# A change to a kernel

A Trainium2 kernel in Tile for eight cores. Each change is traced through the code before it is run; then its result is given, and at the end why.

## The inputs

From the reference program:

~~~python
D_MODEL = 1024
BATCH = 1
SEQ = 256
DEPTH = 2
N_BRANCH = 4
D_BRANCH = 256
S5_GROUP = 16
S5_GROUPS = D_BRANCH // S5_GROUP
S5_STATE = 64
HEAD_DIM = 64
FOX_HEADS = D_BRANCH // HEAD_DIM
SB_HEADS = D_BRANCH // HEAD_DIM
Q_BLOCK = 128
CONV_WIDTH = 31
D_FF = 2816
N_EXPERTS = 8
TOP_K = 2
D_FF_EXPERT = 2816
N_DENSE = (DEPTH + 1) // 2
N_MOE = DEPTH // 2
EPS = 1e-6
N_S5_IN = D_BRANCH
N_FOX_QKV = 3 * D_BRANCH
N_FOX_F = FOX_HEADS
N_CONV_IN = 2 * D_BRANCH
N_SB_QKV = 3 * D_BRANCH
N_GATES = N_BRANCH * D_MODEL
D_PROJ = N_S5_IN + N_FOX_QKV + N_FOX_F + N_CONV_IN + N_SB_QKV + N_GATES
SPLIT_POINTS = [N_S5_IN,
                N_S5_IN + N_FOX_QKV,
                N_S5_IN + N_FOX_QKV + N_FOX_F,
                N_S5_IN + N_FOX_QKV + N_FOX_F + N_CONV_IN,
                N_S5_IN + N_FOX_QKV + N_FOX_F + N_CONV_IN + N_SB_QKV]
kernel_name = "hybrid_s5_fox_conformer_stickbreak_moe"
~~~

The reference program's inputs, by name, type and shape, before any split over the cores:

~~~text
x: bfloat16 [1, 256, 1024]
g_mix: bfloat16 [2, 1024]
w_in: bfloat16 [2, 1024, 6404]
b_forget: bfloat16 [2, 4]
fox_q_gain: bfloat16 [2, 64]
fox_k_gain: bfloat16 [2, 64]
sb_q_gain: bfloat16 [2, 64]
sb_k_gain: bfloat16 [2, 64]
s5_lam_re: bfloat16 [2, 16, 64]
s5_lam_im: bfloat16 [2, 16, 64]
s5_log_dt: bfloat16 [2, 16]
s5_b_re: bfloat16 [2, 16, 64, 16]
s5_b_im: bfloat16 [2, 16, 64, 16]
s5_c_re: bfloat16 [2, 16, 16, 64]
s5_c_im: bfloat16 [2, 16, 16, 64]
s5_d: bfloat16 [2, 256]
s5_w_glu: bfloat16 [2, 256, 256]
conv_w: bfloat16 [2, 31, 256]
conv_b: bfloat16 [2, 256]
conv_ln_g: bfloat16 [2, 256]
conv_ln_b: bfloat16 [2, 256]
w_branch: bfloat16 [2, 4, 256, 1024]
w_out: bfloat16 [2, 1024, 1024]
g_ffn: bfloat16 [2, 1024]
ffn_w1: bfloat16 [1, 1024, 2816]
ffn_w3: bfloat16 [1, 1024, 2816]
ffn_w2: bfloat16 [1, 2816, 1024]
router_w: bfloat16 [1, 1024, 8]
router_b: bfloat16 [1, 8]
moe_w1: bfloat16 [1, 8, 1024, 2816]
moe_w3: bfloat16 [1, 8, 1024, 2816]
moe_w2: bfloat16 [1, 8, 2816, 1024]
~~~

## The kernel

This version passes the check below. Parts that the changes do not touch are left out, as marked.

~~~python
import math
import numpy as np
from concourse import mybir
import concourse.bass as bass
F32 = mybir.dt.float32
F16 = mybir.dt.float16
BF = mybir.dt.bfloat16
AF = mybir.ActivationFunctionType
OP = mybir.AluOpType
AX = mybir.AxisListType
C8 = ("core_a", "core_b", "hbm")
RG = [list(range(8))]
EPS = 1e-6
NEG = -1e30
MAGIC = 12582912.0
TWO_PI = 6.283185307179586
GELU_C = 0.7978845608028654
def input_shard_spec():
    return {
        "w_branch": (None, None, None, C8),
        "w_out": (None, None, C8),
        "ffn_w1": (None, None, C8),
# ... lines 23 to 40 left out
    def __init__(self, ap):
        self.ap = ap
    def __getitem__(self, i):
        return self.ap[i]
def kernel(tc, ins, outs):
    nc = tc.nc
    ins = {k: v[:] for k, v in ins.items()}
    V, S, P, T = nc.vector, nc.scalar, nc.gpsimd, nc.tensor
# ... lines 49 to 51 left out
    CAP = 96
    import contextlib
    with contextlib.ExitStack() as st:
# ... lines 55 to 58 left out
        psum = st.enter_context(tc.psum_pool(name="psum", bufs=7))
        psw = st.enter_context(tc.psum_pool(name="psw", bufs=1))
        def ps(shape, dt=F32):
            full = psum.tile([128, 2048 // mybir.dt.size(dt)], dt, name="ps", tag="ps")
            n = 1
            for s in shape[1:]:
                n *= s
            ap = full[0:shape[0], 0:n]
            if len(shape) == 3:
                ap = ap.rearrange("p (a b) -> p a b", a=shape[1])
            if len(shape) == 4:
                ap = ap.rearrange("p (a b c) -> p a b c", a=shape[1], b=shape[2])
            return ap
        TAGS = {"f1": ([128, 256], F32, 6), "f2": ([128, 2, 256], F32, 2), "h1": ([128, 256], F16, 5), "h2": ([128, 2, 256], F16, 8)}
        def tr(shape, dt=F32, tag=None, bufs=None):
            n = 1
            for x in shape[1:]:
                n *= x
            if n in (256, 512) and tag not in ("mse", "RB") and dt in (F32, F16, BF):
                key = ("f" if dt == F32 else "h") + str(n // 256)
                full = tmp.tile([128, n], dt, name=key, tag=key, bufs=TAGS[key][2])
                ap = full[0:shape[0], :]
                if len(shape) == 3:
                    ap = ap.rearrange("p (a b) -> p a b", a=shape[1])
                return AP_(ap)
            return tmp.tile(shape, dt, name=tag or "tr", tag=tag or ("tr%s_%s" % ("x".join(map(str, shape[1:])), mybir.dt.size(dt))), **({"bufs": bufs} if bufs else {}))
        wsrc = const.tile([128, 512], F16, name="wsrc")
        nc.vector.memset(wsrc[:], 0.0)
        wdst = psw.tile([128, 512], F32, name="wdst")
        def warm(n):
            for _ in range(n):
                T.matmul(wdst[:], wsrc[:, 0:128], wsrc[:], start=True, stop=True)
        class Bulk:
            ahead = 2.2
            def __init__(self):
                self.hist, self.queue = [], []
            def cost(self, ap):
                n = 2
                for x in ap.shape:
                    n *= x
                return max(n / 336e3 * (1 if ap.shape[-1] >= 256 else 2), 0.02)
            def dma_start(self, **kw):
                d = nc.sync.dma_start(**kw)
                t = 0.0
                for e, c in reversed(self.hist):
                    t += c
                    if t > self.ahead:
                        self.after(d, e)
                        break
                self.hist.append((d, self.cost(kw["out"])))
                return d
            def after(self, d, e):
                tc.add_manual_dep(d.ins, e.ins.name, mybir.DependencyInfo(mybir.DependencyClass.Sync, mybir.DependencyReason.DATA), reason="pace")
            def pump(self, n, gate=None):
                for kw in self.queue[:n]:
                    d = self.dma_start(**kw)
                    if gate is not None:
                        self.after(d, gate)
                        gate = None
                del self.queue[:n]
        class Later:
            def dma_start(self, **kw):
                bulk.queue.append(kw)
# ... lines 122 to 124 left out
        xtok = act.tile([128, 2, 1024], BF, name="xtok", tag="xk")
# ... lines 126 to 128 left out
        ones = const.tile([128, 128], F32, name="ones")
        V.memset(ones[:], 1.0)
        ident = const.tile([128, 128], F32, name="ident")
        P.affine_select(out=ident[:], in_=ones[:], pattern=[[-1, 128]], compare_op=OP.is_equal, fill=0.0, base=0, channel_multiplier=1)
        identb = const.tile([128, 128], BF, name="identb")
        V.tensor_copy(identb[:], ident[:])
        rowsA = const.tile([16, 128], BF, name="rowsA")
        S.dma_start(out=rowsA[:], in_=ins["g_mix"].rearrange("l (k p) -> (l k) p", p=128))
        rowsB = const.tile([16, 128], BF, name="rowsB")
        V.memset(rowsB[:], 0.0)
        cvn = const.tile([32, 2, 32], BF, name="cvn")
        V.memset(cvn[:], 0.0)
        bfg = const.tile([128, 2], BF, name="bfg")
# ... lines 142 to 146 left out
        pc = const.tile([128, 16], F32, name="pc")
        rowsL = const.tile([4, 128], BF, name="rowsL")
        ldt = const.tile([128, 2], BF, name="ldt")
        P.dma_start(out=rowsL[0:2, :], in_=ins["s5_lam_re"].rearrange("l g p -> l (g p)"))
        P.dma_start(out=rowsL[2:4, :], in_=ins["s5_lam_im"].rearrange("l g p -> l (g p)"))
# ... lines 152 to 154 left out
        bnat = const.tile([128, 2, 2, 16], BF, name="bnat")
        cnat = const.tile([32, 2, 2, 2, 64], BF, name="cnat")
        for a, nm in ((0, "s5_b_re"), (1, "s5_b_im")):
            P.dma_start(out=bnat[:, a, :, :], in_=ins[nm].rearrange("l j p h -> (j p) l h"))
        tvec = const.tile([128, 256], F32, name="tvec")
# ... lines 160 to 164 left out
        P.dma_start(out=rowsB[8:10, 0:32], in_=ins["s5_d"])
        P.dma_start(out=rowsB[10:12, 0:32], in_=ins["conv_b"])
# ... lines 167 to 170 left out
        P.dma_start(out=bfg[96:97, :], in_=ins["b_forget"].rearrange("l h -> h l"), allow_slow_non_contiguous=True)
        P.dma_start(out=pc[:], in_=tab[bass.ds(pid, 1), :].to_broadcast([128, 16]))
        NMO = 12
# ... lines 174 to 177 left out
        def load_up(f, tiles=None, eng=later):
            for i, (lst, src) in enumerate(((mw1, w1src), (mw3, w3src))):
                if tiles is None:
                    t = wts.tile([128, 8, 256], BF, name="mo", tag="mo", bufs=NMO)[:]
                else:
                    t = tiles[i]
                for hk in range(2):
                    eng.dma_start(out=t[:, 4 * hk:4 * hk + 4, :], in_=src[:, 4 * hk:4 * hk + 4, 256 * f:256 * f + 256])
                lst.append(t)
        class Mixed:
            def __init__(self, eng):
                self.eng, self.n, self.big = eng, 0, []
            def dma_start(self, **kw):
                self.eng.dma_start(**kw)
                self.n += 1
                if self.n % 2 == 0 and self.big:
                    self.eng.dma_start(**self.big.pop(0))
            def rest(self):
                for kw in self.big:
                    self.eng.dma_start(**kw)
        class Take:
            def __init__(self, lst):
                self.lst = lst
            def dma_start(self, **kw):
                self.lst.append(kw)
        def load_mix(l, eng):
            w = wts.tile([128, 8, 1024], BF, name="wp%d" % l, tag="A")
            src = ins["w_in"][l].rearrange("(k p) c -> p k c", p=128)
            def ld(dst, base, width):
                return eng.dma_start(out=w[:, :, dst:dst + width], in_=src[:, :, bass.ds(base, width)])
# ... lines 208 to 221 left out
        def load_mix2(l, eng):
            wg = wts.tile([128, 2, 256], BF, name="wg%d" % l, tag="wg")
            wb = wts.tile([128, 4, 128], BF, name="wb%d" % l, tag="wb")
# ... lines 225 to 229 left out
            wa = wts.tile([128, 4, 128], BF, name="wa%d" % l, tag="wa")
            for a, n in ((0, 1), (1, 3)):
                eng.dma_start(out=wa[64 * a:64 * a + 64, :, :], in_=ins["w_branch"][l, n].rearrange("(h p) c -> p h c", p=64))
            wo = wts.tile([128, 8, 128], BF, name="wo%d" % l, tag="wo")
            for hk in (slice(0, 4), slice(4, 8)):
                eng.dma_start(out=wo[:, hk, :], in_=ins["w_out"][l].rearrange("(k p) c -> p k c", p=128)[:, hk])
            wgp = wts.tile([128, 2, 2, 128], BF, name="wgp%d" % l, tag="wgp")
            return (wg, wgp), wb, wa, wo
        xown = act.tile([128, 2, 128], BF, name="xown")
# ... lines 239 to 244 left out
        rowsC = const.tile([24, 128], BF, name="rowsC")
# ... lines 246 to 249 left out
        fw = wts.tile([128, 8704], BF, name="fw", tag="B")
# ... lines 251 to 260 left out
        rwb = const.tile([128, 8, 9], BF, name="rwb")
# ... lines 262 to 264 left out
        rbb = const.tile([128, 9], BF, name="rbb")
# ... lines 266 to 268 left out
        GA = const.tile([128, 16], F32, name="GA")
        V.tensor_copy(GA[:], gp)
        xs = act.tile([128, 256], F32, name="xs0", tag="xs", bufs=2)
        XH = act.tile([128, 8, 256], F16, name="xh0", tag="xtA")
        XL = act.tile([128, 8, 256], F16, name="xl0", tag="mgaA")
        ssq = const.tile([128, 2], F32, name="ssq")
        junk = act.tile([128, 1024], BF, name="junk", tag="x2b")
        mhalf = const.tile([128, 2], F32, name="mhalf")
        V.memset(mhalf[:], -0.5)
        GL = const.tile([128, 4], F32, name="GL")
# ... lines 279 to 287 left out
        def xhs():
            for k in range(8):
                V.tensor_scalar(XH[:, k, :], pts[k // 4][:, k % 4, :], GA[:, k:k + 1], None, OP.mult)
        def xls(ks):
            for k in ks:
                V.scalar_tensor_tensor(XL[:, k, :], pts[k // 4][:, k % 4, :], GA[:, k:k + 1], XH[:, k, :], OP.mult, OP.subtract)
        rs0 = const.tile([128, 2], F32, name="rs0")
        V.tensor_copy(GL[:], gpb0)
        lre, lim = GL[:, 0:2], GL[:, 2:4]
        dt = const.tile([128, 2], F32, name="dt")
        S.activation(dt[:], ldt[:], AF.Exp)
        mag = const.tile([128, 2], F32, name="mag")
        ph = const.tile([128, 2], F32, name="ph")
        t0 = const.tile([128, 12, 2], F32, name="t0")
# ... lines 302 to 306 left out
        phn = const.tile([128, 2], F32, name="phn")
# ... lines 308 to 310 left out
        CT = const.tile([128, 2, 256], F16, name="CT")
        ST = const.tile([128, 2, 2, 256], F16, name="ST")
        CS1 = const.tile([128, 2, 2], F32, name="CS1")
        SC = 6.283185
        pms = [ps([128, 256]), ps([128, 256])]
        RB0 = tr([128, 256], F16, tag="RB")
        mone = const.tile([128, 1], F32, name="mone")
        V.memset(mone[:], -1.0)
        def kcoef(l, V=V):
            L = slice(l, l + 1)
# ... lines 321 to 327 left out
            if V is P:
                P.tensor_tensor(t0[:, 4, L], t0[:, 3, L], mone[:], OP.pow)
            else:
                V.reciprocal(t0[:, 4, L], t0[:, 3, L])
# ... lines 332 to 336 left out
            V.tensor_tensor(t0[:, 6, L], t0[:, 1, L], lim[:, L], OP.mult)
            V.tensor_tensor(t0[:, 5, L], t0[:, 5, L], t0[:, 6, L], OP.subtract)
            V.tensor_tensor(t0[:, 8, L], t0[:, 5, L], t0[:, 4, L], OP.mult)
        hpi = const.tile([128, 1], F32, name="hpi")
        V.memset(hpi[:], 1.5707963)
        ys_ = []
        ca = const.tile([128, 2], F32, name="ca")
        def angle(l):
            y = tr([128, 256], tag="angy")
            V.tensor_scalar(y[:], tvec[:], ph[:, l:l + 1], None, OP.mult)
            n1 = tr([128, 256], tag="angn")
            V.tensor_scalar(n1[:], y[:], MAGIC, None, OP.add)
            V.scalar_tensor_tensor(y[:], n1[:], MAGIC, y[:], OP.subtract, OP.subtract)
            ys_.append(y)
        def small_trig(l):
            y = ys_[l]
            S.activation(CS1[:, 1, l:l + 1], y[:, 1:2], AF.Sin, scale=-SC)
            S.activation(ca[:, l:l + 1], y[:, 1:2], AF.Abs)
            S.activation(CS1[:, 0, l:l + 1], ca[:, l:l + 1], AF.Sin, scale=-SC, bias=hpi[:])
        def big_trig(l):
            y = ys_[l]
            S.activation(ST[:, l, 0, :], y[:], AF.Sin, scale=-SC)
            S.activation(ST[:, l, 1, :], y[:], AF.Sin, scale=SC)
            S.activation(y[:], y[:], AF.Abs)
            S.activation(CT[:, l, :], y[:], AF.Sin, scale=-SC, bias=hpi[:])
# ... lines 362 to 364 left out
        big_trig(0)
        V.tensor_scalar(ssq[:], ssq[:], 1.0 / 1024, EPS, OP.mult, OP.add)
        P.tensor_tensor(rs0[:], ssq[:], mhalf[:], OP.pow)
        angle(1)
        small_trig(1)
        big_trig(1)
        kcoef(0)
        bm = const.tile([128, 32], F32, name="bm")
# ... lines 373 to 376 left out
        onesb = const.tile([128, 128], BF, name="onesb")
        P.memset(onesb[:], 1.0)
        identh = const.tile([128, 128], F16, name="identh")
        P.tensor_copy(identh[:], ident[:])
        blk = const.tile([128, 128], F32, name="blk")
# ... lines 382 to 384 left out
        epsc = const.tile([128, 4], F32, name="epsc")
        P.memset(epsc[:, 0:1], EPS)
        P.memset(epsc[:, 1:2], 1.0)
        rel = const.tile([128, 256], F32, name="rel")
        P.iota(rel[:], pattern=[[1, 256]], base=0, channel_multiplier=-1, allow_small_or_imprecise_dtypes=True)
        i4 = const.tile([128, 32], F32, name="i4")
        for g in range(4):
            P.tensor_copy(i4[32 * g:32 * g + 32, :], ident[0:32, 0:32])
        BB, CC, CW, DD = [], [], [], []
        def s5_consts(l):
            s5_a(l)
            s5_b(l)
        SB = {}
        def s5_a(l, then=None):
            kim = t0[:, 8, l:l + 1]
            bb = const.tile([128, 2, 32], F32, name="bbn%d" % l)
# ... lines 401 to 404 left out
            for j in range(2):
                sl = slice(64 * j, 64 * j + 64)
                V.scalar_tensor_tensor(bb[sl, 0, 16 * j:16 * j + 16], bnat[sl, 0, l, :], t0[sl, 7, l:l + 1], u1[sl, 0, :], OP.mult, OP.subtract)
                V.scalar_tensor_tensor(bb[sl, 1, 16 * j:16 * j + 16], bnat[sl, 1, l, :], t0[sl, 7, l:l + 1], u1[sl, 1, :], OP.mult, OP.add)
            bt = const.tile([32, 2, 128], F16, name="bt%d" % l)
# ... lines 410 to 422 left out
        def s5_b(l):
            pcx, pw = SB[l]
            ct = const.tile([128, 2, 32], F16, name="ct%d" % l)
# ... lines 426 to 428 left out
            dd = const.tile([32, 32], F16, name="dd%d" % l)
            P.tensor_scalar(dd[:], ident[0:32, 0:32], GB[0:32, 8 + l:9 + l], 0.0, OP.mult, OP.add)
            DD.append(dd)
            wc = const.tile([128, 8], F32, name="wc%d" % l)
# ... lines 433 to 437 left out
            cw = const.tile([128, 8, 32], F16, name="cw%d" % l)
            P.tensor_tensor(cw[:], i4[:].unsqueeze(1).to_broadcast([128, 8, 32]), wc[:].unsqueeze(2).to_broadcast([128, 8, 32]), OP.mult)
            CW.append(cw)
        onesln = const.tile([128, 1], F16, name="onesln")
        P.memset(onesln[:], 1.0 / 256)
        oneslnb = const.tile([128, 1], BF, name="oneslnb")
        P.memset(oneslnb[:], 1.0 / 256)
        mfox = const.tile([128, 256], BF, name="mfox")
        msb = const.tile([128, 256], BF, name="msb")
        bfn = const.tile([128, 2], F32, name="bfn")
        V.memset(bfn[64:96, :], 0.0)
        V.tensor_copy(bfn[96:97, :], bfg[96:97, :])
        GB = const.tile([128, 16], F32, name="GB")
        GC = const.tile([128, 24], F32, name="GC")
        rw = const.tile([128, 8, 18], F16, name="rw")
        tri = const.tile([128, 128], F16, name="tri")
        iot = const.tile([128, CAP], F16, name="iot")
        def late_consts():
            kcoef(1, P)
            P.affine_select(out=tri[:], in_=ones[:], pattern=[[1, 128]], compare_op=OP.is_gt, fill=0.0, base=0, channel_multiplier=-1)
            P.iota(iot[:], pattern=[[1, CAP]], base=0, channel_multiplier=0, allow_small_or_imprecise_dtypes=True)
        def late_consts2():
            s5_consts(1)
        def rw_consts():
# ... lines 462 to 470 left out
            V.tensor_tensor(sel[:], rwb[:], gb, OP.mult)
            V.tensor_tensor(rw[:, :, 9:18], sel[:], rw[:, :, 0:9], OP.subtract)
            diag = act.tile([128, 8, 128], F16, name="diag", tag="xn")
            for k in range(8):
# ... lines 475 to 477 left out
        def scale_ffn():
            for k in range(8):
                V.tensor_scalar(fr1[:, k, :], fw1[:, k, :], GC[:, k:k + 1], None, OP.mult)
            for k in range(7):
                V.tensor_scalar(fr3[:, k, :], fw3[:, k, :], GC[:, k:k + 1], None, OP.mult)
        def scale_ffn2():
            for k in range(7, 8):
                V.tensor_scalar(fr3[:, k, :], fw3[:, k, :], GC[:, k:k + 1], None, OP.mult)
        def buf(shape, name, tag, dt=F16):
            return act.tile(shape, dt, name=name, tag=tag)
        G1 = [buf([128, 4, 256], "g1_%d" % l, "g1_%d" % l) for l in range(2)]
        YAG = [buf([128, 8, 128], "yag%d" % l, "yag%d" % l) for l in range(2)]
# ... lines 490 to 492 left out
        sem_i = [0]
        def bcast(cc, out_ap, in_ap, pattern, sem=None, a2a=False):
            if sem is None:
                sem = cc.sems[sem_i[0]]
                sem_i[0] += 1
            return sem, cc.remote_dma_broadcast_einops(out_ap, in_ap, remote_sem=sem, **({"rearrange": pattern} if a2a else {"repeat": pattern}))
        def allgather(cc, o, i, pattern="R p f -> S p R f", a2a=False):
            sem, n = bcast(cc, o, i, pattern, a2a=a2a)
            cc.wait_inc(sem, n, acquire=[o])
        def root(pq, scale, half=F32):
            ln = tr([128, 256], tag="lnt")
            S.activation(ln[:], pq, AF.Ln, scale=scale, bias=epsc[:, 0:1])
            mse = tr([128, 256], tag="mse")
            V.tensor_scalar(mse[:], pq, scale, EPS, OP.mult, OP.add)
            RB = tr([128, 256], half, tag="RB")
            S.activation(RB[:], ln[:], AF.Exp, scale=-0.5)
            return mse, RB
        def root0():
            for i, q in ((0, rs0), (1, ssq)):
                for j in range(2):
                    T.matmul(pms[i][:, 128 * j:128 * j + 128], q[:, j:j + 1].to_broadcast([128, 128]), ident[:], start=True, stop=True)
            V.tensor_copy(RB0[:], pms[0])
            o_ = tr([128, 256], tag="mse")
            S.copy(o_[:], pms[1])
            return o_, RB0
        def early_consts():
            gpb = ps([128, 16], BF)
            T.transpose(gpb, rowsB[:], identb[0:16, 0:16])
            V.tensor_copy(GB[:], gpb)
            V.tensor_scalar(GB[:, 4:6], GB[:, 4:6], 0.125, None, OP.mult)
        def mid_consts():
            gpc = ps([128, 24], BF)
            T.transpose(gpc, rowsC[:], identb[0:24, 0:24])
            V.tensor_copy(GC[:], gpc)
            po = ps([128, 256], BF)
            for j in range(2):
                T.transpose(po[:, 128 * j:128 * j + 128], xown[:, j, :], identb[:])
            V.tensor_copy(xs[:], po)
        def sumsq(XT, then=None):
            x2 = act.tile([128, 8, 256], BF, name="x2", tag="x2b")
            V.tensor_tensor(x2[:, 0:5, :], XT[:, 0:5, :], XT[:, 0:5, :], OP.mult)
            S.activation(x2[:, 5:8, :], XT[:, 5:8, :], AF.Square)
            if then:
                then()
            pq = ps([128, 256])
            for k in range(8):
                T.matmul(pq, onesb[:], x2[:, k, :], start=(k == 0), stop=(k == 7))
            return pq
        def scale_mix(l, W):
            Wf = W[:].bitcast(F16)
            WH = wts.tile([128, 8, 256], F16, name="wh%d" % l, tag="wh")
            WL = wts.tile([128, 8, 256], F16, name="wl%d" % l, tag="wl")
            for k in range(8):
                g = GA[:, 8 * l + k:8 * l + k + 1]
                S.activation(WH[:, k, :], W[:, k, 0:256], AF.Copy, scale=g)
                V.tensor_scalar(Wf[:, k, 384:481], W[:, k, 384:481], g, None, OP.mult)
            def low(ks):
                for k in ks:
                    g = GA[:, 8 * l + k:8 * l + k + 1]
                    V.scalar_tensor_tensor(WL[:, k, :], W[:, k, 0:256], g, WH[:, k, :], OP.mult, OP.subtract)
            return Wf, WH, WL, low
        def mixer(cc, l, xs, X, Wn, Wv, qkt, pqs, M2, ex, fills, hook):
            wg, wb, wa, wo = M2
            fr = slice(96, 97)
            qk = [ps([128, 256]) for _ in range(2)]
            def proj_qk(a, i):
                Wq, Xq = qkt[i]
                for k in range(8):
                    T.matmul(qk[a], Wq[:, k, 128 * a:128 * a + 128], Xq[:, k, :], start=(i == 0 and k == 0), stop=(i == 1 and k == 7))
            pd = ps([97, 256])
            for k in range(8):
                T.matmul(pd, Wn[:, k, 384:481], X[:, k, :], start=(k == 0), stop=(k == 7))
            mse, RB = pqs()
            XN = act.tile([128, 8, 256], F16, name="xn%d" % l, tag="xn")
            if l:
                for k in range(8):
                    P.tensor_scalar(XN[:, k, :], X[:, k, :], GA[:, 8 * l + k:8 * l + k + 1], 0.0, OP.mult, OP.add)
            proj_qk(0, 0)
            proj_qk(1, 0)
# ... lines 572 to 581 left out
            P.memset(us[:, 0:32], 0.0)
            ff = tr([128, 3, 256], tag="ff", bufs=1)
            P.tensor_scalar(ff[fr, 0, :], pn[fr, :], bfn[fr, l:l + 1], -1.0, OP.add, OP.mult)
            XS = XN if l else X
            def xn(hs):
                for h in hs:
                    P.tensor_tensor(XN[:, 2 * h:2 * h + 2, :], XS[:, 2 * h:2 * h + 2, :], RB[:].unsqueeze(1).to_broadcast([128, 2, 256]), OP.mult)
            xn(range(4))
            pbu = ps([128, 2, 256])
            pbs = ps([128, 2, 256])
            for a in range(2):
                T.matmul(pbu[:, a, :], BB[l][:, a, :], u16[:], start=True, stop=True)
            for a in range(2):
                T.matmul(pbs[:, a, :], BB[l][:, 1 - a, :], u16[:], start=True, stop=True)
            tb = tr([64, 256], tag="tb")
            V.tensor_scalar(tb[32:64, :], pn[64:96, :], -40.0, None, OP.max)
            S.activation(tb[32:64, :], tb[32:64, :], AF.Exp, scale=-1.0)
            S.activation(tb[32:64, :], tb[32:64, :], AF.Ln, bias=epsc[32:64, 1:2])
# ... lines 600 to 618 left out
            for a in range(2):
                pbk[a] = ps([128, 256])
                T.matmul(pbk[a], blk[:], nrm[a][:], start=True, stop=True)
            def norm(a):
                s1 = tr([128, 256], tag="s1")
                V.scalar_tensor_tensor(s1[:], mse[:], EPS, pbk[a], OP.mult, OP.add)
                S.activation(s1[:], s1[:], AF.Ln)
                S.activation(s1[:], s1[:], AF.Exp, scale=-0.5)
                nrm[a] = s1
# ... lines 628 to 631 left out
            def scan(a):
                V.tensor_tensor_scan(w[:, a, :], mag[:, l:l + 1].to_broadcast([128, 256]), m1[:, a, :], 0.0, OP.mult, OP.add)
# ... lines 634 to 644 left out
            e1 = act.tile([32, 2, 256], F16, name="e1_%d" % l, tag="e1", bufs=1)
# ... lines 646 to 660 left out
            V.tensor_tensor(pp[:], w[:], cosb, OP.mult)
            S.activation(ff[fr, 1, :], ff[fr, 0, :], AF.Abs)
            S.activation(ff[fr, 1, :], ff[fr, 1, :], AF.Exp, scale=-1.0)
            S.activation(ff[fr, 1, :], ff[fr, 1, :], AF.Ln, bias=epsc[fr, 1:2])
            QQ = tr([128, 128], tag="QQ")
            V.scalar_tensor_tensor(QQ[:], qk[0][:, bass.ds(vpid, 128)], GB[:, 4 + l:5 + l], nrm[0][:, bass.ds(vpid, 128)], OP.mult, OP.mult)
            KK = tr([128, 256], tag="KK")
            V.scalar_tensor_tensor(KK[:], qk[1], GB[:, 6 + l:7 + l], nrm[1][:], OP.mult, OP.mult)
            V.scalar_tensor_tensor(ff[fr, 0, :], ff[fr, 0, :], 0.0, ff[fr, 1, :], OP.max, OP.add)
            y5 = ps([32, 256])
            T.matmul(y5, DD[l][:], u16[:], start=True, stop=False)
            warm(3)
            T.matmul(y5, CC[l][:, 0, :], pq[:, 1, :], start=False, stop=False)
            T.matmul(y5, CC[l][:, 1, :], pq[:, 0, :], start=False, stop=False)
            T.matmul(y5, CC[l][:, 0, :], pp[:, 0, :], start=False, stop=False)
            T.matmul(y5, CC[l][:, 1, :], pp[:, 1, :], start=False, stop=True)
            y2 = tr([32, 256], tag="y2")
            S.activation(y2[:], y5, AF.Square)
            pz = ps([128, 256])
            T.matmul(pz, identb[:], msb[:], start=True, stop=False)
            pf = ps([128, 256])
            T.matmul(pf, identb[:], mfox[:], start=True, stop=False)
            T.matmul(pz, QQ[64:128, :], KK[64:128, :], start=False, stop=True)
            T.matmul(pf, QQ[0:64, :], KK[0:64, :], start=False, stop=False)
            tz = tr([128, 256], tag="tz")
            V.tensor_scalar(tz[:], pz, 40.0, None, OP.min)
            V.tensor_tensor_scan(ff[fr, 2, :], ff[fr, 0, :], ff[fr, 0, :], 0.0, OP.add, OP.bypass)
            V.scalar_tensor_tensor(y2[:], y2[:], 1.0 / 0.044715, y5, OP.add, OP.mult)
            V.tensor_scalar(y2[:], y2[:], -40.0 / (2.0 * GELU_C * 0.044715), None, OP.max)
            vt = act.tile([128, 2, 128], F16, name="vt%d" % l, tag="vt")
            pv = ps([128, 2, 128])
            for j in range(2):
                for k in range(8):
                    T.matmul(pv[:, j, :], XN[:, k, 128 * j:128 * j + 128], Wv[:, k, 256:384], start=(k == 0), stop=(k == 7))
            T.matmul(pf, ones[fr, :], ff[fr, 2, :], start=False, stop=True, tile_position=(96, 0))
            cc.wait_inc(sem6, n6, acquire=[g1[:, 2:4, :]])
            cu = g1[:, 2:4, :]
            c2 = tr([128, 2, 256], BF, tag="c2")
            S.activation(c2[:], cu, AF.Square)
            pst = ps([128, 2, 2])
            for i, src, on in ((0, cu, onesln), (1, c2, oneslnb)):
                for h in range(2):
                    for k in range(2):
                        T.matmul(pst[:, i, h:h + 1], src[:, k, 128 * h:128 * h + 128], on[:], start=(k == 0), stop=(k == 1))
            S.activation(tz[:], tz[:], AF.Exp)
            S.activation(tz[:], tz[:], AF.Ln, bias=epsc[:, 1:2])
            S.activation(tz[:], tz[:], AF.Exp, scale=-1.0)
            nm = tr([128, 1], tag="nm")
            V.tensor_reduce(nm[:], pf, AX.X, OP.max, negate=True)
            pr = tr([128, 256], F16, tag="pr")
            sm = tr([128, 1], tag="sm")
            S.activation(pr[:], pf, AF.Exp, bias=nm[:], accum_out=sm[:])
            S.copy(vt[:], pv)
            tg = act.tile([128, 4, 256], F16, name="tg%d" % l, tag="tg")
            pgs = [None, None]
            def gate(n):
                if n % 2 == 0:
                    pgs[n // 2] = ps([128, 2, 256])
                for k in range(8):
                    T.matmul(pgs[n // 2][:, n % 2, :], Wv[:, k, 512 + 128 * n:640 + 128 * n], XN[:, k, :], start=(k == 0), stop=(k == 7))
            gate(0)
            S.activation(y2[:], y2[:], AF.Exp, scale=-2.0 * GELU_C * 0.044715)
            S.activation(y2[:], y2[:], AF.Ln, bias=epsc[0:32, 1:2])
            S.activation(y2[:], y2[:], AF.Exp, scale=-1.0)
            sta = tr([128, 4, 2], tag="sta")
            stb = tr([128, 2, 2], F16, tag="stb")
            V.tensor_copy(sta[:, 0:2, :], pst)
            V.tensor_tensor(sta[:, 2, :], sta[:, 0, :], sta[:, 0, :], OP.mult)
            V.tensor_tensor(sta[:, 1, :], sta[:, 1, :], sta[:, 2, :], OP.subtract)
            V.tensor_scalar(sta[:, 1, :], sta[:, 1, :], 0.0, EPS, OP.max, OP.add)
            P.tensor_tensor(sta[:, 2, :], sta[:, 1, :], mhalf[:], OP.pow)
            R = tr([128, 257], tag="R", bufs=1)
            P.memset(R[:, 256:257], 1.0)
            V.tensor_tensor_scan(R[:, 255::-1], tz[:, ::-1], tz[:, ::-1], 1.0, OP.mult, OP.bypass)
            V.reciprocal(sm[:], sm[:])
            pr2 = tr([128, 256], F16, tag="pr2")
            V.tensor_scalar(pr2[:], pr[:], sm[:], None, OP.mult)
            V.tensor_copy(stb[:, 0, :], sta[:, 2, :])
            V.scalar_tensor_tensor(stb[:, 1, :], sta[:, 0, :], -1.0, sta[:, 2, :], OP.mult, OP.mult)
            az = tr([128, 256], F16, tag="az")
            V.tensor_tensor(az[:], R[:, 1:257], R[:, 0:256], OP.subtract)
            pab = ps([128, 2, 256])
            for i in range(2):
                for h in range(2):
                    T.matmul(pab[:, i, 128 * h:128 * h + 128], stb[:, i, h:h + 1].to_broadcast([128, 128]), identh[:], start=True, stop=True)
            pabh = tr([128, 2, 256], F16, tag="pabh")
            S.copy(pabh[:], pab)
# ... lines 748 to 750 left out
            for a, src in ((0, pr2), (1, az)):
# ... lines 752 to 755 left out
                V.tensor_copy(sT[:], pT)
                sTs.append(sT)
                if a == 0:
                    d = V.tensor_tensor(e1[:, 0, :], y5, y2[:], OP.mult)
                    hook("s5", d)
                    sem5 = None
                    n5 = 0
                    for j in range(2):
                        sem5, n = bcast(cc, g1[:, j, :], e1[16 * j:16 * j + 16, 0, :], "R p f -> S (R p) f", sem=sem5)
                        n5 += n
            for a in range(2):
                for j in range(2):
                    T.matmul(py[64 * a:64 * a + 64, :], vt[:, j, 64 * a:64 * a + 64], sTs[a][:, j, :], start=(j == 0), stop=(j == 1))
            gate(1)
            cz = tr([128, 2, 256], F16, tag="cz")
            V.tensor_tensor(cz[:], cu, pabh[:, 0, :].unsqueeze(1).to_broadcast([128, 2, 256]), OP.mult)
            ya = act.tile([128, 128], F16, name="ya%d" % l, tag="ya", bufs=1)
# ... lines 773 to 788 left out
            for j in range(2):
                for k in range(2):
                    T.matmul(pgl[:, j, :], wg[:, k, j, :], g1[:, k, :], start=(k == 0), stop=(k == 1))
            gate(2)
            gate(3)
            hook("gates", None)
            tgl = tr([128, 2, 256], F16, tag="tgl")
# ... lines 796 to 801 left out
            pd4 = act.tile([128, 4, 256], F16, name="pd4_%d" % l, tag="pd4")
# ... lines 803 to 817 left out
            mg = act.tile([128, 256], F16, name="mg%d" % l, tag="mg", bufs=1)
# ... lines 819 to 829 left out
        def exch_x(cc, px, sc, xs, nm, XT, fill, hook):
            x2 = act.tile([128, 256], F32, name="xs" + nm, tag="xs", bufs=2)
            xh = act.tile([128, 256], F16, name="xh" + nm, tag="xh", bufs=1)
# ... lines 833 to 849 left out
        def hook0(at, d):
            if at == "s5":
                bulk.pump(2, d)
            if at == "gates":
                L1["W"] = load_mix(1, later)
                bulk.pump(4)
            if at == "mg":
                bulk.pump(3, d)
            if at == "x":
                bulk.pump(7, d)
# ... lines 860 to 866 left out
        def fill_f():
            L1['s'] = scale_mix(1, W1)
        XT1 = XTm0
        hid = act.tile([128, 3, 256], F16, name="hid")
        FN = (128, 128, 96)
        sent = []
        def ffn_mm(j, a, ks=(0, 8)):
            n = FN[j]
            for k in range(*ks):
                T.matmul(pab_[j][0:n, a, :], (fr1, fr3)[a][:, k, 128 * j:128 * j + n], XT1[:, k, :], start=(k == 0), stop=(k == 7))
        pab_ = [ps([128, 2, 256]) for _ in range(3)]
        ffn_mm(0, 0, (0, 5))
        x2 = act.tile([128, 8, 256], BF, name="x2", tag="x2b")
# ... lines 880 to 886 left out
        rt1 = tr([128, 2], tag="rtok3")
        V.tensor_scalar(rt1[:], pss1, 1.0 / 1024, EPS, OP.mult, OP.add)
        rh1 = tr([128, 2], F16, tag="rh1")
        P.tensor_tensor(rh1[:], rt1[:], mhalf[:], OP.pow)
        ffn_mm(0, 1)
        prb = ps([128, 256])
        for j in range(2):
            T.matmul(prb[:, 128 * j:128 * j + 128], rh1[:, j:j + 1].to_broadcast([128, 128]), identh[:], start=True, stop=True)
        RB = tr([128, 256], F16, tag="RB")
        V.tensor_copy(RB[:], prb)
# ... lines 897 to 902 left out
        def hid_a(j):
            n = FN[j]
            abs_[j] = ab = tr([128, 2, 256], F16, tag="ab")
            tas[j] = ta = tr([128, 256], F16, tag="ta")
            V.tensor_tensor(ab[0:n, 0, :], pab_[j][0:n, 0, :], RB[0:n, :], OP.mult)
            S.activation(ta[0:n], ab[0:n, 0, :], AF.Tanh, scale=0.5)
        def hid_b(j):
            n = FN[j]
            V.tensor_tensor(abs_[j][0:n, 1, :], pab_[j][0:n, 1, :], RB[0:n, :], OP.mult)
        def hid_c(j):
            n = FN[j]
            ab, ta = abs_[j], tas[j]
            V.scalar_tensor_tensor(ta[0:n], ta[0:n], 1.0, ab[0:n, 0, :], OP.add, OP.mult)
            d = V.tensor_tensor(hid[0:n, j, :], ta[0:n], ab[0:n, 1, :], OP.mult)
            sent.append(bcast(cc, hga[0:n, j], hid[0:n, j, :], "R p f -> S p R f"))
            return d
# ... lines 919 to 940 left out
        wB = wts.tile([128, 8704], BF, name="wB", tag="B")
        for f in range(2):
            load_up(6 + f, [wB[:, 4096 * f + 2048 * i:4096 * f + 2048 * i + 2048].rearrange("p (k c) -> p k c", k=8) for i in range(2)])
        hmx = act.tile([128, 3 * 8 * 256], F16, name="hmx", tag="hga")
        hm = hmx[:, 0:22 * CAP].rearrange("p (f c) -> p f c", f=22)
        def load_w2(n):
            for i in range(n):
                c, f = len(mw2) // 6, 4 * (len(mw2) % 6)
                if len(mw2) == 0:
                    t = act.tile([128, 4, 512], BF, name="w2a", tag="xtA")[:]
                elif len(mw2) == 1:
                    t = act.tile([128, 4, 512], BF, name="w2b", tag="mgaA")[:]
                elif len(mw2) == 2:
                    t = hmx[:, 4096:6144].bitcast(BF).rearrange("p (f c) -> p f c", f=4)
                else:
                    t = wts.tile([128, 4, 512], BF, name="mo", tag="mo", bufs=NMO)[:]
                for hk in range(0, min(4, 22 - f), 2):
                    later.dma_start(out=t[:, hk:hk + 2, :], in_=w2src[:, f + hk:f + hk + 2, 512 * c:512 * c + 512])
                mw2.append(t)
        def hook1(at, d):
# ... lines 961 to 966 left out
            if at == "gates":
                wA = wts.tile([128, 8192], BF, name="wA", tag="A")
                for f in range(2):
                    load_up(8 + f, [wA[:, 4096 * f + 2048 * i:4096 * f + 2048 * i + 2048].rearrange("p (k c) -> p k c", k=8) for i in range(2)])
                load_up(10, [wts.tile([128, 8, 256], BF, name="up10%d" % i, tag=t)[:] for i, t in enumerate(("wh", "wl"))])
# ... lines 972 to 988 left out
        x2 = act.tile([128, 8, 256], BF, name="x2", tag="x2b")
# ... lines 990 to 994 left out
        rtok = tr([128, 2], tag="rtok3")
        V.tensor_scalar(rtok[:], pss, 1.0 / 1024, EPS, OP.mult, OP.add)
        S.activation(rtok[:], rtok[:], AF.Ln)
        S.activation(rtok[:], rtok[:], AF.Exp, scale=-0.5)
        diag = L1["diag"]
        pts3 = []
        for i in range(4):
            pt = ps([128, 4, 128])
            for k in range(4):
                kk = 4 * (i % 2) + k
                T.matmul(pt[:, k, :], XT3[:, kk, 128 * (i // 2):128 * (i // 2) + 128], diag[:, kk, :], start=True, stop=True)
            pts3.append(pt.rearrange("p k c -> p (k c)"))
        xk3 = act.tile([128, 2, 1024], F16, name="xk3", tag="xk")
# ... lines 1008 to 1014 left out
        for j in range(2):
            V.max(m8[:, j, :], lg[:, j, 0:8])
        l1 = tr([128, 6, 2], tag="l1")
        mask = act.tile([128, 2], F16, name="mask")
        V.tensor_tensor(mask[:], lg[:, :, 8], m8[:, :, 1], OP.is_ge)
        rm = act.tile([128, 2], F32, name="rm")
# ... lines 1021 to 1023 left out
        ppos = ps([128, 2])
        T.matmul(ppos, tri[:], mask[:], start=True, stop=False)
        T.matmul(ppos[:, 1:2], onesb[:], mask[:, 0:1], start=False, stop=True)
        pcnt = ps([128, 1])
        for j in range(2):
            T.matmul(pcnt, onesb[:], mask[:, j:j + 1], start=(j == 0), stop=(j == 1))
        cnt = act.tile([1, 1], mybir.dt.int32, name="cnt")
        pos = act.tile([128, 2], F32, name="pos")
        V.tensor_copy(pos[:], ppos)
        Sr = act.tile([128, 2, CAP], F16, name="Sr")
        for j in range(2):
            V.tensor_scalar(Sr[:, j, :], iot[:], pos[:, j:j + 1], rm[:, j:j + 1], OP.is_equal, OP.mult)
        hg = act.tile([128, 8, CAP], F16, name="hg")
        def gather():
            for kk in range(2):
                pg = ps([128, 4, CAP])
                for k in range(4):
                    for j in range(2):
                        T.matmul(pg[:, k, :], xk3[:, j, 128 * (4 * kk + k):128 * (4 * kk + k) + 128], Sr[:, j, :], start=(j == 0), stop=(j == 1))
                (S.copy if kk else V.tensor_copy)(hg[:, 4 * kk:4 * kk + 4, :], pg)
        gather()
        V.tensor_copy(cnt[:], pcnt[0:1, :])
        V.tensor_tensor(l1[:, 1, :], lg[:, :, 8], m8[:, :, 0], OP.subtract)
        V.tensor_tensor(l1[:, 4, :], m8[:, :, 1], m8[:, :, 0], OP.subtract)
        S.preload_act_table_set("exp_and_others")
        S.activation(l1[:, 1, :], l1[:, 1, :], AF.Exp)
# ... lines 1050 to 1053 left out
        wcomb = act.tile([128, 2], F32, name="wcomb")
        V.scalar_tensor_tensor(wcomb[:], l1[:, 1, :], 0.5, mask[:], OP.mult, OP.mult)
        Sw = act.tile([128, 2, CAP], F16, name="Sw")
        SwT = act.tile([CAP, 2, 128], F16, name="SwT")
        def up(f, ws):
            pab = ps([128, 2, 2, CAP])
            for a, wsrc in enumerate(ws):
                for i in range(2):
                    for k in range(8):
                        T.matmul(pab[:, a, i, :], wsrc[:, k, 128 * i:128 * i + 128], hg[:, k, :], start=(k == 0), stop=(k == 7))
            ta = tr([128, 2, CAP], F16, tag="tam")
            S.activation(ta[:], pab[:, 0], AF.Tanh, scale=0.5)
            V.scalar_tensor_tensor(ta[:], ta[:], 1.0, pab[:, 0], OP.add, OP.mult)
            V.tensor_tensor(hm[:, 2 * f:2 * f + 2, :], ta[:], pab[:, 1], OP.mult)
# ... lines 1068 to 1082 left out
        posp = act.tile([128, 2], F32, name="posp")
        V.tensor_copy(posp[:], pos[:])
        ysum = act.tile([CAP, 1024], F32, name="ysum", tag="xn")
        def more_tokens():
            V.tensor_scalar(posp[:], posp[:], float(CAP), None, OP.subtract)
            for j in range(2):
                V.tensor_scalar(Sr[:, j, :], iot[:], posp[:, j:j + 1], rm[:, j:j + 1], OP.is_equal, OP.mult)
# ... lines 1090 to 1096 left out
            with tc.For_i(0, 2816, 256, iteration_sync="staggered") as fo:
                ws = []
                for src in (w1src, w3src):
                    t = wts.tile([128, 8, 256], BF, name="mo", tag="mo", bufs=NMO)
                    nc.sync.dma_start(out=t[:], in_=src[:, :, bass.ds(fo, 256)])
                    ws.append(t)
                t = wts.tile([128, 2, 1024], BF, name="mo", tag="mo", bufs=NMO)
# ... lines 1104 to 1123 left out
            for c in range(2):
                for j in range(2):
                    po2 = ps([128, 512])
                    T.matmul(po2, SwT[:, j, :], yg[:, 512 * c:512 * c + 512], start=True, stop=True)
                    o = yo[:, j, 4 * c:4 * c + 4, :].rearrange("p a b -> p (a b)")
                    V.tensor_tensor(o, po2, o, OP.add)
        yg = act.tile([CAP, 1024], F16, name="yg")
        yo = act.tile([128, 2, 8, 128], F16, name="yo", tag="x2b")
        yT = act.tile([128, 8, CAP], F16, name="yT", tag="xn")
        def down(acc, c, d, f):
            T.matmul(acc, mw2[6 * c + f // 4][:, f % 4, 128 * d:128 * d + 128], hm[:, f, :], start=(f == 0), stop=(f == 21))
        def done(acc, c, d):
            (V.tensor_copy if d % 2 else S.copy)(yT[:, 4 * c + d, :], acc)
        def turn(pt, c, d):
            T.transpose(pt[:, d, :], yT[:, 4 * c + d, :], identh[:])
        def keep(pt, c, d0, d1, eng):
            eng(yg[:, 512 * c + 128 * d0:512 * c + 128 * d1], pt[:, d0:d1, :].rearrange("p a b -> p (a b)"))
        def spread(po, c, d0, d1):
            for j in range(2):
                T.matmul(po[j][:, 128 * d0:128 * d1], SwT[:, j, :], yg[:, 512 * c + 128 * d0:512 * c + 128 * d1], start=True, stop=True)
        def put(po, c, d0, d1):
            for j in range(2):
                (V.tensor_copy if j else S.copy)(yo[:, j, 4 * c + d0:4 * c + d1, :].rearrange("p a b -> p (a b)"), po[j][:, 128 * d0:128 * d1])
# ... lines 1147 to 1188 left out
        ob = act.tile([128, 2, 128], BF, name="ob")
# ... lines 1190 to 1201 left out
~~~

## The check

Each version is built for the chip and then run in the instruction-level simulator with its race detector on. The run must end, and the outputs must be finite and agree with the reference within bounds. A version can fail by a data race, a semaphore race, a deadlock, NaN or inf, wrong values, a read of memory that it has not written, or a refusal by the build. The simulator fills memory that was never written with NaN and refuses most reads of bytes that still belong to an earlier tile. Tile gives a tile its slot at its first write; tiles of one tag take their slots in the order in which the code first writes them, while other ready work may be reordered; a deadlock over slots is found when the kernel is built. The race detector takes semaphore waits and drains, with what follows from them, as order. Queue order serves between TensorE's matmuls and transposes, except in the row-tile case below; on another engine it does not order a compute instruction's write after an earlier compute instruction's read, whatever the distance. It also counts as data races, when nothing orders them, two engines on one PSUM bank and 32-partition quadrant, reads included; two matmuls from different row tiles of one tiling mode into one bank and quadrant; and two Pool instructions in which different Q7 cores both read or both write the same 16 partitions, the cores being counted from each operand's start partition. A wait on an engine's compute instruction covers its earlier compute instructions. Most reads of SBUF or PSUM bytes last written under another tensor's name are refused, padding included.

## Change 1, to the kernel above

~~~diff
--- before.py
+++ after.py
@@ -667,6 +667,7 @@
             KK = tr([128, 256], tag="KK")
             V.scalar_tensor_tensor(KK[:], qk[1], GB[:, 6 + l:7 + l], nrm[1][:], OP.mult, OP.mult)
             V.scalar_tensor_tensor(ff[fr, 0, :], ff[fr, 0, :], 0.0, ff[fr, 1, :], OP.max, OP.add)
+            V.tensor_tensor_scan(ff[fr, 2, :], ff[fr, 0, :], ff[fr, 0, :], 0.0, OP.add, OP.bypass)
             y5 = ps([32, 256])
             T.matmul(y5, DD[l][:], u16[:], start=True, stop=False)
             warm(3)
@@ -682,17 +683,6 @@
             T.matmul(pf, identb[:], mfox[:], start=True, stop=False)
             T.matmul(pz, QQ[64:128, :], KK[64:128, :], start=False, stop=True)
             T.matmul(pf, QQ[0:64, :], KK[0:64, :], start=False, stop=False)
-            tz = tr([128, 256], tag="tz")
-            V.tensor_scalar(tz[:], pz, 40.0, None, OP.min)
-            V.tensor_tensor_scan(ff[fr, 2, :], ff[fr, 0, :], ff[fr, 0, :], 0.0, OP.add, OP.bypass)
-            V.scalar_tensor_tensor(y2[:], y2[:], 1.0 / 0.044715, y5, OP.add, OP.mult)
-            V.tensor_scalar(y2[:], y2[:], -40.0 / (2.0 * GELU_C * 0.044715), None, OP.max)
-            vt = act.tile([128, 2, 128], F16, name="vt%d" % l, tag="vt")
-            pv = ps([128, 2, 128])
-            for j in range(2):
-                for k in range(8):
-                    T.matmul(pv[:, j, :], XN[:, k, 128 * j:128 * j + 128], Wv[:, k, 256:384], start=(k == 0), stop=(k == 7))
-            T.matmul(pf, ones[fr, :], ff[fr, 2, :], start=False, stop=True, tile_position=(96, 0))
             cc.wait_inc(sem6, n6, acquire=[g1[:, 2:4, :]])
             cu = g1[:, 2:4, :]
             c2 = tr([128, 2, 256], BF, tag="c2")
@@ -702,6 +692,15 @@
                 for h in range(2):
                     for k in range(2):
                         T.matmul(pst[:, i, h:h + 1], src[:, k, 128 * h:128 * h + 128], on[:], start=(k == 0), stop=(k == 1))
+            pv = ps([128, 2, 128])
+            def pvm(i):
+                j, k = i // 8, i % 8
+                T.matmul(pv[:, j, :], XN[:, k, 128 * j:128 * j + 128], Wv[:, k, 256:384], start=(k == 0), stop=(k == 7))
+            for i in range(4):
+                pvm(i)
+            T.matmul(pf, ones[fr, :], ff[fr, 2, :], start=False, stop=True, tile_position=(96, 0))
+            tz = tr([128, 256], tag="tz")
+            V.tensor_scalar(tz[:], pz, 40.0, None, OP.min)
             S.activation(tz[:], tz[:], AF.Exp)
             S.activation(tz[:], tz[:], AF.Ln, bias=epsc[:, 1:2])
             S.activation(tz[:], tz[:], AF.Exp, scale=-1.0)
@@ -710,25 +709,31 @@
             pr = tr([128, 256], F16, tag="pr")
             sm = tr([128, 1], tag="sm")
             S.activation(pr[:], pf, AF.Exp, bias=nm[:], accum_out=sm[:])
+            vt = act.tile([128, 2, 128], F16, name="vt%d" % l, tag="vt")
+            for i in range(4, 16):
+                pvm(i)
             S.copy(vt[:], pv)
+            sta = tr([128, 4, 2], tag="sta")
+            stb = tr([128, 2, 2], F16, tag="stb")
+            V.tensor_copy(sta[:, 0:2, :], pst)
+            V.scalar_tensor_tensor(y2[:], y2[:], 1.0 / 0.044715, y5, OP.add, OP.mult)
+            V.tensor_tensor(sta[:, 2, :], sta[:, 0, :], sta[:, 0, :], OP.mult)
+            V.tensor_scalar(y2[:], y2[:], -40.0 / (2.0 * GELU_C * 0.044715), None, OP.max)
+            V.tensor_tensor(sta[:, 1, :], sta[:, 1, :], sta[:, 2, :], OP.subtract)
+            V.tensor_scalar(sta[:, 1, :], sta[:, 1, :], 0.0, EPS, OP.max, OP.add)
+            P.tensor_tensor(sta[:, 2, :], sta[:, 1, :], mhalf[:], OP.pow)
             tg = act.tile([128, 4, 256], F16, name="tg%d" % l, tag="tg")
             pgs = [None, None]
-            def gate(n):
+            def gate(n, ks=(0, 8)):
                 if n % 2 == 0:
                     pgs[n // 2] = ps([128, 2, 256])
-                for k in range(8):
+                for k in range(*ks):
                     T.matmul(pgs[n // 2][:, n % 2, :], Wv[:, k, 512 + 128 * n:640 + 128 * n], XN[:, k, :], start=(k == 0), stop=(k == 7))
             gate(0)
+            gate(1)
             S.activation(y2[:], y2[:], AF.Exp, scale=-2.0 * GELU_C * 0.044715)
             S.activation(y2[:], y2[:], AF.Ln, bias=epsc[0:32, 1:2])
             S.activation(y2[:], y2[:], AF.Exp, scale=-1.0)
-            sta = tr([128, 4, 2], tag="sta")
-            stb = tr([128, 2, 2], F16, tag="stb")
-            V.tensor_copy(sta[:, 0:2, :], pst)
-            V.tensor_tensor(sta[:, 2, :], sta[:, 0, :], sta[:, 0, :], OP.mult)
-            V.tensor_tensor(sta[:, 1, :], sta[:, 1, :], sta[:, 2, :], OP.subtract)
-            V.tensor_scalar(sta[:, 1, :], sta[:, 1, :], 0.0, EPS, OP.max, OP.add)
-            P.tensor_tensor(sta[:, 2, :], sta[:, 1, :], mhalf[:], OP.pow)
             R = tr([128, 257], tag="R", bufs=1)
             P.memset(R[:, 256:257], 1.0)
             V.tensor_tensor_scan(R[:, 255::-1], tz[:, ::-1], tz[:, ::-1], 1.0, OP.mult, OP.bypass)
@@ -756,6 +761,7 @@
                 V.tensor_copy(sT[:], pT)
                 sTs.append(sT)
                 if a == 0:
+                    gate(2, (0, 2))
                     d = V.tensor_tensor(e1[:, 0, :], y5, y2[:], OP.mult)
                     hook("s5", d)
                     sem5 = None
@@ -763,10 +769,11 @@
                     for j in range(2):
                         sem5, n = bcast(cc, g1[:, j, :], e1[16 * j:16 * j + 16, 0, :], "R p f -> S (R p) f", sem=sem5)
                         n5 += n
+            gate(2, (2, 5))
             for a in range(2):
                 for j in range(2):
                     T.matmul(py[64 * a:64 * a + 64, :], vt[:, j, 64 * a:64 * a + 64], sTs[a][:, j, :], start=(j == 0), stop=(j == 1))
-            gate(1)
+            gate(2, (5, 8))
             cz = tr([128, 2, 256], F16, tag="cz")
             V.tensor_tensor(cz[:], cu, pabh[:, 0, :].unsqueeze(1).to_broadcast([128, 2, 256]), OP.mult)
             ya = act.tile([128, 128], F16, name="ya%d" % l, tag="ya", bufs=1)
@@ -789,7 +796,6 @@
             for j in range(2):
                 for k in range(2):
                     T.matmul(pgl[:, j, :], wg[:, k, j, :], g1[:, k, :], start=(k == 0), stop=(k == 1))
-            gate(2)
             gate(3)
             hook("gates", None)
             tgl = tr([128, 2, 256], F16, tag="tgl")
~~~

### Trace

1. The diff, hunk by hunk.
 - Hunk 1 moves the `ff[fr, 2, :]` scan up to just after `ff[fr, 0, :]` is finished; VectorE, tile `ff`, partition 96.
 - Hunk 2 takes out `tz`, the scan, the two `y2` operations, `vt`, `pv` with its 16 matmuls, and the last `pf` matmul.
 - Hunk 3 puts `pv` after `pst`, issues 4 of its matmuls, then the last `pf` matmul, then writes `tz`.
 - Hunk 4 issues `pvm(4..15)` after the `pr` activation, moves the `sta` chain up, puts the two `y2` operations back, gives `gate` a range `ks`, and calls `gate(1)` beside `gate(0)`.
 - Hunk 5 adds `gate(2, (0, 2))` before the `e1` multiply.
 - Hunk 6 adds `gate(2, (2, 5))` before the `py` matmuls and replaces `gate(1)` by `gate(2, (5, 8))`.
 - Hunk 7 drops the whole `gate(2)` before `gate(3)`.

2. The scan. Does it read `ff[fr, 0, :]` before that is complete? The line directly above, `V.scalar_tensor_tensor(ff[fr, 0, :], ... OP.max, OP.add)`, is its writer, and Tile records that read-after-write dependency. On VectorE a semaphore is needed between two such instructions, as the Trainium skill's page "VectorE: DVE Perf Modes" states, and Tile emits it from the tracked access. The only reader of `ff[fr, 2, :]` printed here is the last `pf` matmul, still later. Closed.

3. `pf`. Its group is `identb`×`mfox` with `start=True`, then `QQ[0:64]` with `start=False`, then `ones[fr, :]` with `stop=True`. Between the last two now stand the `pst` matmuls and 4 `pvm` calls; all write other `ps` tiles, each a full 2 KiB bank, so none clears the bits of `pf`. The row groups are 64 rows and then a 32-row tile at 96, so these are not two tiles of one tiling mode. `nm` and `pr` read `pf` after the closing matmul in text order. No fault there.

4. `pv`. With i = 0, 1, 2, 3: j = 0, k = 0..3, start on i = 0. With i = 4..7: j = 0, k = 4..7. With i = 8: j = 1, k = 0 and start is true, clearing the bank's bits after half 0 is complete; its data stay. With i = 15: j = 1, k = 7, stop. `pv` is bound once, outside `pvm`, so all sixteen land in one tile. `S.copy(vt[:], pv)` follows i = 15. The split group is sound.

5. `tz`, `y2`, `sta`. `tz` is written from `pz` before its first Exp; `pz` is complete by then. `y2` is squared from `y5`, then receives the multiply and the clamp, then Exp: the same sequence as before. In tag f1 the printed order remains KK, y2, tz. `sta[:, 0:2, :]` is copied from `pst` before `sta[:, 2, :]`, then subtraction, clamp and Pool pow; `stb` reads after. `P.tensor_tensor(sta[:, 2, :], ...)` has SBUF operands only. These hold.

6. Is there a wait cycle? The last `pf` matmul and `pv` now stand behind `cc.wait_inc(sem6, ...)` and the `pst` matmuls. The `sem5` broadcasts come later in both versions. The lines that send on `sem6` are left out, but `sem6` and `n6` are already defined at the wait, so the send precedes this text; no printed line makes it depend on `pf` or `pv`. No cycle appears.

7. `gate(0)` then `gate(1)`. n = 0: `n % 2 == 0`, so `pgs[0] = ps([128, 2, 256])`, k = 0..7 into half 0. n = 1: no allocation, k = 0..7 into half 1 of the same bank; its k = 0 start clears bits, but half 0 has ended. Correct.

8. `gate(2, ...)` in three pieces. Does the split group stay in one tile, as `pvm` does? The allocation stands inside `gate`: `if n % 2 == 0: pgs[n // 2] = ps([128, 2, 256])`, with no test of `ks`.
 - `gate(2, (0, 2))`: `pgs[1]` is tile A; k = 0 starts, k = 1 adds.
 - `gate(2, (2, 5))`: 2 % 2 == 0 again, so `pgs[1]` becomes tile B; k = 2, 3, 4, all `start=False`.
 - `gate(2, (5, 8))`: `pgs[1]` becomes tile C; k = 5, 6, 7, all `start=False`, stop on 7.
 - `gate(3)`: no allocation; half 1 of C, k = 0..7, complete and correct.
 The name `pgs[1]` ends bound to C. A's k = 0, 1 and B's k = 2..4 cannot be reached afterwards.

9. What does C half 0 hold? At most the products for k = 5, 6, 7 out of eight, plus whatever its bank held where the written-bit was set. The Trainium skill's page "PSUM — Partial Sum Buffer" says that a matmul without `first_mm` adds where the bit is set and overwrites where it is clear, and that a missing first flag raises no error. If the bits are clear, the gate is a sum over 3/8 of the contraction. If they are set, an earlier tile's numbers are added too. Neither equals the full projection for branch 2.

10. Could this surface as a refused read rather than wrong numbers? Every byte of C's two halves is written under C's own name before a consumer can read it, so later reads of C are allowed. Only the implicit accumulate could touch an earlier tile's bytes. Whether that counts as a refused read rests on how the simulator treats an add steered by written-bits, and the bits themselves depend on the slot's previous user. That stays a possible alternative. An overflow to NaN would need odd stale bit patterns, and is less likely.

11. Slots. Tiles A and B have only TensorE writers, so each can be released after its last matmul. They add pressure on the 7 slots but hold nothing for long; `y5` is released after the `e1` multiply, which waits on no later gate. A deadlock over slots does not follow from the printed lines; the allocations of `pT` and `py` are left out.

12. Is the gate's result used? The consuming lines are left out, but `tg` has four 256-wide planes and four gates are computed per layer, so all four branch gates presumably feed the merge. The fault recurs for l = 0 and l = 1, on every core.

13. Weighing. The certain fault, on every schedule, is the re-allocation in step 8: gate 2 loses k = 0..4. It stops no instruction by itself, so the forecast is finite outputs that disagree with the reference. The next possibility is a refusal at the accumulate onto an earlier tile's bytes. The other moves hold.

Verdict before the run: it gives wrong values (chance of passing: 3 in 100).

### Result

The version read memory that it had not written, or went out of bounds.

~~~text
concourse.bass_interp.WorkerFailure: Worker process crashed during simulation: 1 (exit code 1), 2 (exit code 1), 3 (exit code 1), 4 (exit code 1), 5 (exit code 1), 6 (exit code 1), 7 (exit code 1), 8 (exit code 1)
Worker 1 raised RuntimeError: Attempt to read data for psum tensor ps_702 (id: 33) accessed memory that's potentially conflicting with
- ps_605 (line 62, id: 26)
(The other workers' errors are in this exception's `raised`, and on stderr.)
~~~

## Trying a fix

Step 8 found it, and step 10 named this outcome. `ps_702` is likely tile B, on which `gate(2, (2, 5))` opens with `start=False`; the refused read would be that accumulate, onto bytes still held by `ps_605` from line 62, the allocation in `ps`. Only the piece starting at k = 0 may allocate.

~~~diff
--- before.py
+++ after.py
@@ -726,5 +726,5 @@
             pgs = [None, None]
             def gate(n, ks=(0, 8)):
-                if n % 2 == 0:
+                if n % 2 == 0 and ks[0] == 0:
                     pgs[n // 2] = ps([128, 2, 256])
                 for k in range(*ks):
~~~

All three pieces of gate 2 now accumulate k = 0..7 in one tile, and `gate(3)` fills its other half afterwards, so the foreign bytes are overwritten at k = 0 before any add. New risk: `pgs[1]` holds one of the 7 slots from before the `e1` multiply until its consumers, beside `y5`, `pgs[0]` and likely `py`, `pT` and `pgl`. Left-out allocations could make that a deadlock, but the count seems to fit. A pass is likely. Chance of passing: 88 in 100.

The patched version passed the check.

The run confirms that allocating only in the piece with k = 0 removes the refused read, and that no slot deadlock or wrong value follows; it was not run on a chip. It does not show which tile `ps_702` was. That reading, and the forecast's slot count over `py`, `pT` and `pgl`, rest partly on left-out lines. The patch cures the fault and keeps every move of the change.

## Why change 1 failed

By the Trainium skill's page "PSUM — Partial Sum Buffer", a matmul without `first_mm` adds where the written-bit is set. The simulator takes that add as a read, so an earlier tile's bytes are refused. Before the change each `gate(n)` ran k = 0 to 7 in one call, so an even gate's allocation and its start came together.

A chip would be harmed (not run): the surviving half 0 lacks k = 0 to 4, and stale sums may be added, with no error raised.

The trace in hindsight. Step 8 found the fault. Steps 10 and 13 ranked its outcome wrongly. Step 10 correctly said "Only the implicit accumulate could touch an earlier tile's bytes", then left a refused read as "a possible alternative". The check already says that most reads of bytes last written under another tensor's name are refused, and the accumulate rule in step 9 makes a `start=False` matmul onto set bits a read of the old contents.

Both cases of step 9 hold, but it did not weigh set bits against clear ones. With `bufs=7` and many earlier `ps` tiles written by matmuls, which leave their bits set, leftover set bits were to be expected under at least one of the new tiles entered without a start (B and C, in both layers). Such a read stops the run at the matmul, before any output is compared, so a refused read should have stood ahead of wrong values. Step 13's "It stops no instruction by itself" is false.

To carry over. When a PSUM accumulation group is split over several calls of a helper, check that all its pieces write one tile: allocate it once, outside the helper as `pv` is, or in the piece that carries `start=True`. A new tile that nothing else has written, and whose first matmul has `start=False`, adds onto its slot's previous contents wherever bits are set, which this check refuses as a read before any values are compared.
